# A change to a kernel

A Trainium2 kernel in raw Bass. Each change is traced through the code before it is run; then its result is given, and at the end why.

## The inputs

From the reference program:

~~~python
D_MODEL = 1024
BATCH = 1
SEQ = 256
DEPTH = 2
DEC_BATCH = 1
DEC_SEQ = 64
PAST_LEN = 512
CHUNK = 64
EPS = 1e-6
NEG_INF = -1e30
POOL_WINDOWS = (2, 4, 8, 16)
POOL_GROUPS = 4
POOL_GROUP_DIM = D_MODEL // 8
POOL_WIDTH = POOL_GROUPS * POOL_GROUP_DIM
POOL_HIST = 16 - 1
SWA_HEADS = 8
SWA_KV_HEADS = 2
SWA_HEAD_DIM = 64
SWA_GROUP = SWA_HEADS // SWA_KV_HEADS
SWA_WIDTH = SWA_HEADS * SWA_HEAD_DIM
SWA_KV_WIDTH = SWA_KV_HEADS * SWA_HEAD_DIM
WINDOW = 128
WINDOW_CHUNKS = WINDOW // CHUNK
BAND = WINDOW + CHUNK
NUM_BUCKETS = 32
MAX_DISTANCE = 128
MLA_HEADS = 8
MLA_NOPE_DIM = 64
MLA_ROPE_DIM = 32
MLA_QK_DIM = MLA_NOPE_DIM + MLA_ROPE_DIM
MLA_V_DIM = 64
MLA_Q_LORA = 384
MLA_KV_LORA = 256
MLA_WIDTH = MLA_HEADS * MLA_V_DIM
ROPE_THETA = 10000.0
Q_BLOCK = 128
N_BRANCH = 3
D_FF = -(-8 * D_MODEL // (3 * 256)) * 256
OFF_SWA_Q = POOL_WIDTH
OFF_SWA_K = OFF_SWA_Q + SWA_WIDTH
OFF_SWA_V = OFF_SWA_K + SWA_KV_WIDTH
OFF_MLA_Q = OFF_SWA_V + SWA_KV_WIDTH
~~~

The reference program's inputs, by name, type and shape:

~~~text
x_prompt: float32 [1, 256, 1024]
x_sample: float32 [1, 64, 1024]
cache_mla_latent: float32 [2, 1, 512, 256]
cache_mla_krope: float32 [2, 1, 512, 32]
cache_swa_k: float32 [2, 1, 128, 2, 64]
cache_swa_v: float32 [2, 1, 128, 2, 64]
state_pool: float32 [2, 1, 15, 512]
rel_bias: float32 [32, 8]
norm_mix: float32 [2, 1024]
w_in: float32 [2, 1024, 5024]
pool_w: float32 [2, 4, 128, 128]
pool_scale: float32 [2, 512]
swa_q_norm: float32 [2, 64]
swa_k_norm: float32 [2, 64]
swa_sink: float32 [2, 8]
mla_q_norm: float32 [2, 384]
mla_w_qup: float32 [2, 384, 768]
mla_kv_norm: float32 [2, 256]
mla_w_kvup: float32 [2, 256, 1024]
mla_qk_q_norm: float32 [2, 96]
mla_qk_k_norm: float32 [2, 96]
w_branch_pool: float32 [2, 512, 1024]
w_branch_swa: float32 [2, 512, 1024]
w_branch_mla: float32 [2, 512, 1024]
w_out: float32 [2, 1024, 1024]
norm_ffn: float32 [2, 1024]
w_gate_up: float32 [2, 1024, 5632]
w_down: float32 [2, 2816, 1024]
~~~

## The kernel

This version passes the check below. Parts that the changes do not touch are left out, as marked.

~~~python
import math
from contextlib import ExitStack
import concourse.bass as bass
import numpy as np
from concourse import mybir
F32 = mybir.dt.float32
F32R = mybir.dt.float32r
ALU = mybir.AluOpType
ACT = mybir.ActivationFunctionType
AX = mybir.AxisListType
ds = bass.ds
DEPTH, D, SEQ, DEC, PAST = 2, 1024, 256, 64, 512
T = SEQ + DEC
KC = D // 128
DFF = 2816
FC = DFF // 128
EPS = 1e-6
CHUNK, WINDOW, BAND = 64, 128, 192
MH, QK, NOPE, ROPE = 8, 96, 64, 32
NKEY = SEQ + DEC + PAST
KP = NKEY // 2
SK = (DEC + PAST) // 2
KB = -(-NKEY // 128)
KPART = ((0, 3), (3, KB))
POOLS = (2, 4, 8, 16)
HIST = 15
FULLW = HIST + SEQ + HIST + DEC
MSCALE = 1.0 / math.sqrt(QK)
U_KV, U_KR, U_QL, U_KVK, U_KVV, U_POOL, U_SK, U_SV, U_SQ, U_PW, U_QUP, U_GATE, U_MERGE, U_OUT, U_FFN, U_DOWN = (
    0, 2, 3, 6, 7, 8, 12, 13, 14, 18, 19, 22, 46, 58, 66, 110)
NU = 132
RING = 4
LEAD = 3
T_KV, T_KR, T_QL, T_K, T_V, T_POOL, T_SK, T_SV, T_SQ, T_TV, T_PY, T_Q, T_ATT, T_MERGE, T_FFN = (
    0, 2, 3, 6, 14, 21, 25, 26, 27, 31, 33, 37, 45, 86, 102)
NT = 146
ITEMS, SW_ITEMS = 9, 5
BR_GATES = 12
def gate_unit(g):
    return U_GATE + (g if g < BR_GATES else BR_GATES + 3 * (g - BR_GATES))
def branch_unit(b, r):
    return U_GATE + BR_GATES + 3 * r + 1 + b
def gate_tile(g):
    if g < BR_GATES:
        return T_ATT + g + (0 if g < 2 else (g - 2) // 2)
    return T_ATT + BR_GATES + SW_ITEMS + 6 * (g - BR_GATES)
def branch_tile(b, m):
    return T_ATT + BR_GATES + SW_ITEMS + 6 * (m // 2) + 1 + 2 * b + m % 2
def item_tile(i):
    return T_ATT + (4 + 3 * i if i < SW_ITEMS else BR_GATES + SW_ITEMS + 6 * (i - SW_ITEMS) + 5)
N_KV, N_Q, N_SWK, NNORM = 0, 1, 2, 3
NSTAT = NNORM + 2
C_MIX, C_FFN, C_PS, C_SWQ, C_SWK, C_MQ, C_MKV, C_GQ, C_GK, C_SINK, NPAR = 0, 8, 16, 20, 21, 22, 25, 27, 28, 29, 33
K_ONES, K_BLK, K_ID, K_TAB, K_COR, K_EPS, K_ROW, K_NEG, NCST = 0, 128, 256, 384, 704, 768, 770, 898, 962
VBLK = [(0, 128), (64, 128), (256, 128), (128, 64), (192, 64), (384, 64)]
SWA = [(0, 64, 0, None), (0, 128, 0, None), (0, 192, 0, 3), (64, 192, 1, 4), (256, 192, 2, 5)]
class Signals:
    def __init__(self, sem):
        self.x_in0 = sem("x_in0")
        self.x_in1 = sem("x_in1")
        self.par_in = sem("par_in")
        self.cst_in = sem("cst_in")
        self.rb_in = sem("rb_in")
        self.x_ready = sem("x_ready")
        self.h_high = sem("h_high")
        self.h_ready = sem("h_ready")
        self.sq_ready = sem("sq_ready")
        self.sq_used = sem("sq_used")
        self.rstd_ready = sem("rstd_ready")
        self.cache_lat = sem("cache_lat")
        self.cache_kr = sem("cache_kr")
        self.cache_k = sem("cache_k")
        self.cache_v = sem("cache_v")
        self.cache_hist = sem("cache_hist")
# ... lines 75 to 142 left out
        self.down_full = sem("down_full")
        self.down_used = sem("down_used")
        self.out_lat = sem("out_lat")
        self.out_rest = sem("out_rest")
        self.y_done = sem("y_done")
        self.dve_step = sem("dve_step")
        self.pool_step = sem("pool_step")
def trunk(nc, w_all, x_in, par_in, cst_in, rb_in, oh_in, lat_in, kr_in, swk_in, swv_in, hist_in,
          y_out, lat_out, kr_out, k_out, v_out, pool_out, scratch):
    base = [(nc.sbuf_base + 63) // 64 * 64]
    def at(name, shape, dt, offset):
        return nc.alloc_sbuf_tensor_at(name, shape, dt, offset=offset)
    def size(shape):
        return int(np.prod(shape[1:])) * 4
    def sb(name, shape, dt=F32):
        t = at(name, shape, dt, base[0])
        base[0] += (size(shape) + 31) // 32 * 32
        return t
    X = sb("X", [128, KC, T])
    AH = sb("AH", [128, KC, T], F32R)
    AL = sb("AL", [128, KC, T], F32R)
    raw = sb("raw", [128, RING, 1024])
    WH = sb("WH", [128, RING, 1024], F32R)
    WL = sb("WL", [128, RING, 1024], F32R)
    rstd = sb("rstd", [128, T])
    ssum = sb("ssum", [128, T])
    bias = sb("bias", [128, 4, BAND])
    cst = sb("cst", [128, NCST])
    par = sb("par", [128, DEPTH * NPAR])
    small = sb("small", [128, 32])
    rq = sb("rq", [128, 20])
    rw = sb("rw", [128, 20])
    kgain = sb("kgain", [128, DEPTH])
    sel = sb("sel", [MH, MH], F32R)
    r0 = base[0]
    yPH = sb("yPH", [128, 4, T], F32R)
    yPL = sb("yPL", [128, 4, T], F32R)
    SQ = at("SQ", [128, 4, T], F32, r0)
    krt = at("krt", [128, 3, T], F32, r0 + 4 * T * 4)
    r1 = base[0]
    Kt = sb("Kt", [96, MH, NKEY])
    V = sb("V", [128, 7, 512])
    rQ = base[0]
    Q = sb("Q", [96, MH, T])
    rz = base[0]
    qz = sb("qz", [128, 4, 5, 128])
    Vs = sb("Vs", [128, 6, 128])
    kT = sb("kT", [128, 448])
    qsr = at("qsr", [128, 4, T], F32, rQ)
    kvr = at("kvr", [128, 2, T], F32, rQ)
# ... lines 193 to 195 left out
    BH = at("BH", [128, KC, T], F32R, r1)
    BL = at("BL", [128, KC, T], F32R, r1 + KC * T * 4)
    mt = at("mt", [128, 2, T], F32, r1 + 2 * KC * T * 4)
    msum = at("msum", [128, 2, T], F32, r1 + (2 * KC + 2) * T * 4)
    gm = at("gm", [128, 2, T], F32, r1 + (2 * KC + 4) * T * 4)
    actH = at("actH", [128, FC, T], F32R, r1)
    actL = at("actL", [128, FC, T], F32R, r1 + FC * T * 4)
    r2 = base[0]
    G = sb("G", [128, 16, T])
    yAH = sb("yAH", [128, 8, T], F32R)
    yAL = sb("yAL", [128, 8, T], F32R)
    Ps = sb("Ps", [128, 4, BAND])
    PTs = sb("PTs", [128, 512])
    o = r2
    ckvH = at("ckvH", [128, 2, NKEY], F32R, o)
# ... lines 211 to 243 left out
    psum = nc.alloc_psum_tensor("psum", [128, 8, 512], F32)
    s = Signals(nc.alloc_semaphore)
    raw_ready = [nc.alloc_semaphore(f"raw_ready{i}") for i in range(RING)]
    DVE_STEPS, POOL_STEPS = 40, 10
    def tbank(t):
        return 4 + t % 4
    def col(c, l, rows=slice(0, 128), n=1):
        return par[rows, ds(l * NPAR + c, n)]
    ones = cst[:, K_ONES:K_ONES + 128]
    blk = cst[:, K_BLK:K_BLK + 128]
# ... lines 254 to 260 left out
    def used(l, u):
        if u >= U_DOWN:
            half, i = divmod(u - U_DOWN, FC // 2)
            if i < FC // 2 - 1:
                return s.down_used, l * (FC - 2) + half * (FC // 2 - 1) + i + 1
            return s.down_full, l * KC + 4 * half + 4
        if u >= U_FFN:
            return s.tile_full, l * NT + T_FFN + u - U_FFN + 1
# ... lines 269 to 279 left out
            t = T_Q + (2, 5, 7)[u - U_QUP]
        elif u == U_PW:
            t = T_PY + 3
        elif u >= U_POOL:
            t = T_POOL + u - U_POOL
        else:
            t = T_V + 6 if u == U_KVV else T_K + 7 if u == U_KVK else u
        return s.tile_full, l * NT + t + 1
    ctx = ExitStack()
    block = ctx.enter_context(nc.Block())
    @block.sync
    def _(sp):
        sp.dma_start(par[:], par_in).then_inc(s.par_in, 16)
        sp.dma_start(X[:, 0:4, :], x_in[:, 0:4, :]).then_inc(s.x_in0, 16)
        sp.dma_start(raw[:, 0, :], w_all[0]).then_inc(raw_ready[0], 16)
        sp.dma_start(X[:, 4:8, :], x_in[:, 4:8, :]).then_inc(s.x_in1, 16)
        sp.dma_start(raw[:, 1, :], w_all[1]).then_inc(raw_ready[1], 16)
        for q in range(2, RING):
            sp.dma_start(raw[:, q, :], w_all[q]).then_inc(raw_ready[q], 16)
        sp.dma_start(cst[:], cst_in).then_inc(s.cst_in, 16)
        sp.wait_ge(s.brel_copied, 1)
        sp.dma_start(scratch.rearrange("h (q r) -> h q r", r=257)[:, :, 0:255],
                     brel[:, None, 0:255].to_broadcast([8, 64, 255])).then_inc(s.brel_out, 16)
        sp.wait_ge(s.brel_out, 16)
        for hq in range(2):
            for t in range(4):
                src = scratch[4 * hq + t, 63:63 + 64 * 256].rearrange("(q r) -> q r", q=64)[:, 0:BAND]
                sp.dma_start(bias[hq * 64:hq * 64 + 64, t, :], src).then_inc(s.bias_in, 16)
        with sp.Fori(1, DEPTH * NU // RING) as i:
            for q in range(RING):
                sp.wait_ge(s.split_ready, i * RING + (q - RING + 1))
                sp.dma_start(raw[:, q, :], w_all[ds(i * RING + q, 1)].rearrange("a p n -> (a p) n")) \
                    .then_inc(raw_ready[q], 16)
        for q in range(LEAD):
            sp.wait_ge(s.split_ready, DEPTH * NU - RING + q + 1)
            sp.dma_start(raw[:, q, :], w_all[DEPTH * NU + q]).then_inc(raw_ready[q], 16)
        for h in range(2):
            sp.wait_ge(s.x_ready, 16 * DEPTH + 4 * h + 4)
            sp.dma_start(y_out[:, 4 * h:4 * h + 4, :], X[:, 4 * h:4 * h + 4, :]).then_inc(s.y_done, 16)
        sp.wait_ge(s.y_done, 32)
        sp.wait_ge(s.out_lat, 16 * DEPTH)
        sp.wait_ge(s.out_rest, 7 * 16 * DEPTH)
    @block.tensor
    def _(pe):
        mm = nc.tensor.matmul
        def products(out, slot, c0, cols, high, low, first, last):
            mm(out, WH[:, slot, c0:c0 + cols], high, start=first, stop=False)
            mm(out, WH[:, slot, c0:c0 + cols], low, start=False, stop=False)
            return mm(out, WL[:, slot, c0:c0 + cols], high, start=False, stop=last)
        def open_tile(l, t):
            if t >= 4:
                pe.wait_ge(s.tile_free, l * NT + t - 3)
        def dense(l, u, t):
            open_tile(l, t)
            pe.wait_ge(s.split_ready, l * NU + u + 1)
            out = psum[:, tbank(t), 0:T]
            for k in range(KC):
                last = products(out, u % RING, k * 128, 128, AH[:, k, :], AL[:, k, :], k == 0, k == KC - 1)
            last.then_inc(s.tile_full, 1)
        def two_dense(l, u, banks, ah, al, ready, value, done, between=None):
            for k0, k1 in ((0, KC - 1), (KC - 1, KC)):
                if k1 == KC and between is not None:
                    between()
                for q in range(2):
                    if k0 == 0:
                        pe.wait_ge(s.split_ready, l * NU + u + q + 1)
                    for k in range(k0, k1):
                        if q == 0:
                            pe.wait_ge(ready, value + k + 1)
                        last = products(psum[:, banks[q], 0:T], (u + q) % RING, k * 128, 128, ah[:, k, :], al[:, k, :],
                                        k == 0, k == KC - 1)
                    if k1 == KC:
                        last.then_inc(done, 1)
        def stat_bank(l, idx):
            if idx >= 4:
                pe.wait_ge(s.std_ready, l * NSTAT + idx - 3)
            return idx % 4
        def stat_one(l, n, sem, value, mat, rows, sq, width):
            b = stat_bank(l, n + 1)
            pe.wait_ge(sem, value)
            mm(psum[0:rows, b, 0:width], mat, sq, start=True, stop=True).then_inc(s.stat_full, 1)
        def stat_mix(l, which):
            b = stat_bank(l, 0 if which == 0 else NSTAT - 1)
            pe.wait_ge(s.cst_in, 16)
            pe.wait_ge(s.sq_used, 16 * l + 8 * which + 8)
            mm(psum[:, b, 0:T], ones, ssum[:], start=True, stop=True).then_inc(s.stat_full, 1)
        def stat_k(l, h):
            if h == 0:
                pe.wait_ge(s.std_ready, l * NSTAT + 2)
            for part, (b0, b1) in enumerate(KPART):
                pe.wait_ge(s.sq_k, l * 16 + 2 * h + part + 1)
                for b in range(b0, b1):
                    n = min(128, NKEY - b * 128)
                    last = mm(psum[0:n, 0, b * MH + h:b * MH + h + 1], sqf[0:QK, b * 128:b * 128 + n], ones[0:QK, 0:1],
                              start=True, stop=True)
                last.then_inc(s.k_stat, 1)
        def turn_k(l):
            pe.wait_ge(s.k_recip, l + 1)
            for b in range(KB):
                n = min(128, NKEY - b * 128)
                last = mm(psum[0:MH, 1 + b // 4, (b % 4) * 128:(b % 4) * 128 + n], kin[0:n, b * MH:b * MH + MH],
                          ident[0:n, 0:n], start=True, stop=True)
            last.then_inc(s.k_turned, 1)
        def spread_k(l, e):
            h, j = divmod(e, 2)
            if e == 0:
                pe.wait_ge(s.k_low, 2 * l + 2)
                pe.wait_ge(s.sel_ready, l + 1)
            if e >= 2:
                pe.wait_ge(s.k_applied, 16 * l + e - 1)
            row = sel[:, h:h + 1].to_broadcast([MH, 128])
            mm(psum[:, 1 + j, 0:KP], row, kinH[:, j * KP:(j + 1) * KP], start=True, stop=False)
            mm(psum[:, 1 + j, 0:KP], row, kinL[:, j * KP:(j + 1) * KP], start=False, stop=True) \
                .then_inc(s.k_spread, 1)
# ... lines 394 to 438 left out
        def values(l, i):
# ... lines 440 to 445 left out
            if i < 5:
                _, _, first, second = SWA[i]
                for kv in range(2):
# ... lines 449 to 453 left out
                    last = mm(out, Vs[:, first, rows], p1, start=True, stop=second is None)
                    if second is not None:
                        p2 = qz[0:64, :, i, :].rearrange("k t (a q) -> k a t q", a=2)[:, kv]
                        last = mm(out, Vs[0:64, second, kv * 64:kv * 64 + 64], p2, start=False, stop=True)
            else:
                pe.wait_ge(s.pt_copied_act, 7 * l + i - 1)
                for hq in range(2):
                    h = 2 * (i - 5) + hq
                    rows = slice(hq * 64, hq * 64 + 64)
                    mm(psum[rows, b, 0:256], V[:, 0, h * 64:h * 64 + 64], PTm[:, hq * 384:hq * 384 + 256],
                       start=True, stop=False)
                    mm(psum[rows, b, 128:256], V[:, 1, h * 64:h * 64 + 64], PTm[:, hq * 384 + 256:hq * 384 + 384],
                       start=False, stop=True)
                    for kk in range(5):
                        n = 128 if kk < 4 else 64
# ... lines 469 to 472 left out
        def gate(l, g):
            dense(l, gate_unit(g), gate_tile(g))
        def branch(l, u, t, yh, yl, k0):
            pe.wait_ge(s.split_ready, l * NU + u + 1)
            for m2 in range(2):
                open_tile(l, t + m2)
                for k in range(4):
                    last = products(psum[:, tbank(t + m2), 0:T], u % RING, (4 * m2 + k) * 128, 128,
                                    yh[:, k0 + k, :], yl[:, k0 + k, :], k == 0, k == 3)
                last.then_inc(s.tile_full, 1)
        def ffn_pair(l, j, q0):
            for q in (q0, q0 + 1):
                t = T_FFN + q
                pe.wait_ge(s.tile_free, l * NT + j * 4 + (t - 3))
                pe.wait_ge(s.split_ready, l * NU + j * 4 + (U_FFN + q + 1))
                slot = (U_FFN + q) % RING
                for k in range(KC):
                    last = products(psum[:, tbank(t), 0:T], slot, k * 128, 128, AH[:, k, :], AL[:, k, :],
                                    k == 0, k == KC - 1)
                last.then_inc(s.tile_full, 1)
        pe.wait_ge(s.rb_in, 32)
        mm(psum[0:8, 0, 0:256], rb[:], onehot[:], start=True, stop=True).then_inc(s.brel_mm, 1)
        pe.wait_ge(s.brel_copied, 1)
        with pe.Fori(0, DEPTH) as l:
            two_dense(l, U_KV, (tbank(T_KV), tbank(T_KV + 1)), AH, AL, s.h_ready, 16 * l, s.tile_full,
                      between=lambda: stat_mix(l, 0))
            dense(l, U_KR, T_KR)
            dense(l, U_QL, T_QL)
            b = stat_bank(l, N_KV + 1)
            pe.wait_ge(s.sq_kv, l + 1)
            for m in range(2):
                last = mm(psum[:, b, 0:T], ones, SQ[:, m, :], start=m == 0, stop=m == 1)
            last.then_inc(s.stat_full, 1)
            dense(l, U_QL + 1, T_QL + 1)
            dense(l, U_QL + 2, T_QL + 2)
            pe.wait_ge(s.split_ready, l * NU + U_KVK + 1)
            pe.wait_ge(s.ckv_ready, 2 * l + 2)
            for p in range(4):
                for j in range(2):
# ... lines 512 to 517 left out
                    last.then_inc(s.tile_full, 1)
            pe.wait_ge(s.split_ready, l * NU + U_KVV + 1)
            for kb in range(7):
                t = T_V + kb
# ... lines 522 to 524 left out
                for c in range(2):
# ... lines 526 to 528 left out
                    wl = WL[:, U_KVV % RING, c * 512:c * 512 + 512]
                    mm(out, kh, wh, start=c == 0, stop=False)
                    mm(out, kl, wh, start=False, stop=False)
                    last = mm(out, kh, wl, start=False, stop=c == 1)
                last.then_inc(s.tile_full, 1)
                if kb in (2, 6):
# ... lines 535 to 574 left out
            spread_k(l, 7)
            pe.wait_ge(s.split_ready, l * NU + U_PW + 1)
            for g in range(4):
                t = T_PY + g
# ... lines 579 to 583 left out
            for h in range(MH):
                t = T_Q + h
                open_tile(l, t)
                pe.wait_ge(s.split_ready, l * NU + U_QUP + (3 * h + 2) // 8 + 1)
                for c in range(3):
                    e = 3 * h + c
# ... lines 590 to 627 left out
            for m in range(2, KC):
                if m >= 4:
                    pe.wait_ge(s.x_ready, 16 * l + 8 + m - 3)
                pe.wait_ge(s.split_ready, l * NU + U_OUT + m + 1)
                for k in range(KC):
                    last = products(psum[:, m % 4, 0:T], (U_OUT + m) % RING, k * 128, 128, BH[:, k, :], BL[:, k, :],
# ... lines 634 to 642 left out
            for half in range(2):
                if half == 1:
                    pe.wait_ge(s.tile_free, l * NT + NT)
                for i in range(FC // 2):
                    u = U_DOWN + half * (FC // 2) + i
                    pe.wait_ge(s.split_ready, l * NU + u + 1)
                    for kk in range(2):
                        k = 2 * i + kk
                        if half == 0:
                            pe.wait_ge(s.act_ready, FC * l + k + 1)
                        for m in range(4):
                            last = products(psum[:, 4 * half + m, 0:T], u % RING, (4 * kk + m) * 128, 128,
# ... lines 655 to 660 left out
    def _(act):
        A = nc.scalar.activation
        def high(l, u):
            act.wait_ge(raw_ready[u % RING], (l * (NU // RING) + u // RING + 1) * 16)
            if u >= RING:
                act.wait_ge(*used(l, u - RING))
            nc.scalar.copy(WH[:, u % RING, :], raw[:, u % RING, :]).then_inc(s.high_ready, 1)
        def norm_chunk(l, which, k, high=True, square=True):
            if high:
                act.wait_ge(s.x_ready, 16 * l + 8 * which + k + 1)
                A(AH[:, k, :], X[:, k, :], ACT.Copy, scale=col((C_MIX, C_FFN)[which] + k, l)).then_inc(s.h_high, 1)
            if square:
                if k >= 4:
                    act.wait_ge(s.sq_used, 16 * l + 8 * which + k - 3)
                A(SQ[:, k % 4, :], X[:, k, :], ACT.Square).then_inc(s.sq_ready, 1)
        def window_query(l, t):
            act.wait_ge(s.tile_free, l * NT + T_SQ + t + 1)
            A(SQ[:, t, :], qsr[:, t, :], ACT.Square).then_inc(s.sq_swq, 1)
            if t == 0:
                act.wait_ge(s.qz_zero, l + 1)
            for hq in range(2):
                rows = slice(hq * 64, hq * 64 + 64)
                ins = A(qz[rows, t, :, hq * 64:hq * 64 + 64], qsr[rows, t, :].rearrange("p (c q) -> p c q", c=5),
                        ACT.Copy, scale=col(C_SWQ, l, rows))
            ins.then_inc(s.qz_ready, 1)
        def root(l, n, rows, width, count, e=eps):
            idx = n + 1
            act.wait_ge(s.stat_full, l * NSTAT + idx + 1)
            if n == 0:
                act.wait_ge(s.rstd_ready, 2 * l + 1)
            if n >= 2:
                act.wait_ge(s.stat_applied, l * NNORM + n - 1)
            A(stdk[0:rows, n % 2, 0:width], psum[0:rows, idx % 4, 0:width], ACT.Sqrt, scale=1.0 / count,
              bias=e[0:rows]).then_inc(s.std_ready, 1)
        def square_k(l, h):
            act.wait_ge(s.kcopied, 8 * l + h + 1)
            for part, (b0, b1) in enumerate(KPART):
                if h > 0:
                    act.wait_ge(s.k_stat, 16 * l + 2 * h + part - 1)
                c = slice(b0 * 128, min(b1 * 128, NKEY))
                A(sqf[0:QK, c], Kt[0:QK, h, c], ACT.Square).then_inc(s.sq_k, 1)
        def root_stream(l, which):
            idx = 0 if which == 0 else NSTAT - 1
            act.wait_ge(s.stat_full, l * NSTAT + idx + 1)
            A(stdk[:, 0, 0:T], psum[:, idx % 4, 0:T], ACT.Sqrt, scale=1.0 / D, bias=eps).then_inc(s.std_ready, 1)
        def gate_tanh(l, g):
            act.wait_ge(s.tile_free, l * NT + gate_tile(g) + 1)
            A(G[:, g, :], G[:, g, :], ACT.Tanh, scale=0.5).then_inc(s.gate_ready, 1)
# ... lines 709 to 724 left out
        def turned(l, i):
            if i < 2:
                return
            act.wait_ge(s.pt_full, l * ITEMS + i + 1)
            if i < SW_ITEMS:
                nc.scalar.copy(qz[0:64, :, i, :], psum[0:64, 3, :].rearrange("p (t n) -> p t n", t=4)) \
                    .then_inc(s.pt_copied_act, 1)
                return
            nc.scalar.copy(PTm[:, 768:1280], psum[:, 2, :])
            nc.scalar.copy(PTm[0:64, 1280:1408], psum[0:64, 3, 0:128]).then_inc(s.pt_copied_act, 1)
        def branch_high(l, i):
            act.wait_ge(s.tile_full, l * NT + item_tile(i) + 1)
            if i < 5:
                out = yAH[:, 0:4, i * 64:i * 64 + 64]
                src = psum[:, tbank(item_tile(i)), 0:256].rearrange("p (t q) -> p t q", t=4)
            else:
                out, src = yAH[:, i - 1, :], psum[:, tbank(item_tile(i)), 0:T]
            nc.scalar.copy(out, src).then_inc(s.ya_high, 1)
        def ffn_high(l, j, f_off):
            act.wait_ge(s.fp_ready, l * FC + j * 2 + (f_off + 1))
            A(actH[:, ds(j * 2 + f_off, 1), :].rearrange("p a n -> p (a n)"), fp[:, f_off % 2, :], ACT.Copy,
              scale=0.5).then_inc(s.act_high, 1)
        def ffn_pair(l, j, p, first=False):
            for q in (2 * p, 2 * p + 1):
                if first and q == 0:
                    high(l, U_FFN + LEAD)
                    root_stream(l, 1)
                else:
                    u = U_FFN + q + LEAD
                    act.wait_ge(raw_ready[u % RING], (l * (NU // RING) + j + (u // RING + 1)) * 16)
                    act.wait_ge(s.tile_full, l * NT + j * 4 + (T_FFN + q))
                    nc.scalar.copy(WH[:, u % RING, :], raw[:, u % RING, :]).then_inc(s.high_ready, 1)
                if q == 2 * p:
                    if not (first and p == 0):
                        ffn_high(l, j, p - 1)
                    act.wait_ge(s.tile_free, l * NT + j * 4 + (T_FFN + 2 * p + 1))
                    A(fth[:, p, :], fa[:, p, :], ACT.Tanh, scale=0.5).then_inc(s.th_ready, 1)
        act.dma_start(rb[:], rb_in).then_inc(s.rb_in, 16)
        act.dma_start(onehot[:], oh_in).then_inc(s.rb_in, 16)
        for u in range(LEAD):
            act.wait_ge(raw_ready[u], 16)
            nc.scalar.copy(WH[:, u, :], raw[:, u, :]).then_inc(s.high_ready, 1)
        act.wait_ge(s.par_in, 16)
        with act.Fori(0, DEPTH) as l:
            for k in range(4):
                norm_chunk(l, 0, k, square=False)
            for k in range(4):
                norm_chunk(l, 0, k, high=False)
            for k in range(4, KC):
                norm_chunk(l, 0, k)
            act.wait_ge(s.cst_in, 16)
            nc.scalar.copy(sel[:], ident[0:MH, 0:MH]).then_inc(s.sel_ready, 1)
            lay = lambda a: a[ds(l, 1)]
            act.dma_start(ckv[:, :, T:NKEY], lay(lat_in).rearrange("a p c n -> (a p) c n")).then_inc(s.cache_lat, 16)
            act.dma_start(krT[64:96, T:NKEY], lay(kr_in).rearrange("a p n -> (a p) n")).then_inc(s.cache_kr, 16)
            act.dma_start(full[:, :, HIST + SEQ:2 * HIST + SEQ],
                          lay(hist_in).rearrange("a p g n -> (a p) g n")).then_inc(s.cache_hist, 16)
            act.dma_start(kT[:, 256:384], lay(swk_in).rearrange("a p n -> (a p) n")).then_inc(s.cache_k, 16)
            act.dma_start(vT[:, 256:384], lay(swv_in).rearrange("a p n -> (a p) n")).then_inc(s.cache_v, 16)
            high(l, 3)
            root_stream(l, 0)
            high(l, 4)
            high(l, 5)
            act.wait_ge(s.cache_lat, 16 * l + 16)
            nc.scalar.copy(ckvH[:, :, T:NKEY], ckv[:, :, T:NKEY]).then_inc(s.ckv_cache_high, 1)
            act.wait_ge(s.tile_free, l * NT + T_KV + 2)
            A(SQ[:, 0:2, :], kvr[:], ACT.Square).then_inc(s.sq_kv, 1)
            high(l, 6)
            root(l, N_KV, 128, T, 256)
            act.wait_ge(s.stat_applied, l * NNORM + N_KV + 1)
# ... lines 795 to 797 left out
            act.dma_start(lay(kr_out).rearrange("a p n -> (a p) n"), krT[64:96, 0:T]).then_inc(s.out_rest, 16)
            high(l, 7)
            high(l, 8)
            high(l, 9)
            act.wait_ge(s.tile_free, l * NT + T_QL + 3)
            A(SQ[:, 0:3, :], qlr[:], ACT.Square).then_inc(s.sq_q, 1)
            for e in range(8):
                act.wait_ge(s.tile_full, l * NT + T_K + e + 1)
                nc.scalar.copy(Kt[0:64, 2 * (e // 2) + 1, (e % 2) * KP:(e % 2 + 1) * KP],
                               psum[64:128, tbank(T_K + e), 0:KP]).then_inc(s.k_odd, 1)
            high(l, 10)
            act.wait_ge(s.tile_free, l * NT + T_K + 2)
            square_k(l, 0)
# ... lines 811 to 888 left out
            for i in range(SW_ITEMS):
                high(l, gate_unit(2 + 2 * i) + LEAD)
                if i > 0:
                    gate_tanh(l, 2 * i)
                    gate_tanh(l, 2 * i + 1)
                high(l, gate_unit(3 + 2 * i) + LEAD)
                turned(l, i)
                if i + 1 < SW_ITEMS:
                    softmax_exp(l, i + 1)
                branch_high(l, i)
            for j in range(4):
                i = SW_ITEMS + j
                high(l, gate_unit(BR_GATES + j) + LEAD)
                softmax_exp(l, i)
                if j == 0:
                    gate_tanh(l, BR_GATES - 2)
                    gate_tanh(l, BR_GATES - 1)
                gate_tanh(l, BR_GATES + j)
                high(l, branch_unit(0, j) + LEAD)
                turned(l, i)
                high(l, branch_unit(1, j) + LEAD)
                branch_high(l, i)
            for r in range(4):
                u0, t0 = U_MERGE + 3 * r, T_MERGE + 4 * r
                for q in range(2):
                    high(l, u0 + q + LEAD)
                for q in range(2):
                    act.wait_ge(s.tile_free, l * NT + t0 + q + 1)
                    A(gm[:, q, :], gm[:, q, :], ACT.Tanh, scale=0.5).then_inc(s.gate_ready, 1)
                high(l, u0 + 2 + LEAD)
                for q in range(2):
                    m = 2 * r + q
                    act.wait_ge(s.msum_ready, 8 * l + m + 1)
                    A(BH[:, m, :], msum[:, q, :], ACT.Copy, scale=0.5).then_inc(s.m_high, 1)
            for m in range(KC):
                high(l, U_OUT + m + LEAD)
                if m > 0:
                    norm_chunk(l, 1, m - 1)
            norm_chunk(l, 1, 7)
            ffn_pair(l, 0, 0, first=True)
            ffn_pair(l, 0, 1)
            with act.Fori(1, FC // 2) as j:
                ffn_pair(l, j, 0)
                ffn_pair(l, j, 1)
            ffn_high(l, FC // 2 - 1, 1)
            for u in range(U_DOWN, NU):
                high(l, u + LEAD)
    @block.vector
    def _(dve):
        v = nc.vector
        TT, STT = v.tensor_tensor, v.scalar_tensor_tensor
        step = [0]
        def link(l, ins):
            ins.then_inc(s.dve_step, 1)
            step[0] += 1
            dve.wait_ge(s.dve_step, l * DVE_STEPS + step[0])
        def low(l, u):
            dve.wait_ge(s.high_ready, l * NU + u + 1)
            TT(WL[:, u % RING, :], raw[:, u % RING, :], WH[:, u % RING, :].bitcast(F32), ALU.subtract) \
                .then_inc(s.split_ready, 1)
        def full_tile(l, t):
            dve.wait_ge(s.tile_full, l * NT + t + 1)
            return psum[:, tbank(t), :]
        def scaled(l, t, out):
            p = full_tile(l, t)
            TT(out, p[:, 0:T], rstd[:], ALU.mult).then_inc(s.tile_free, 1)
        def norm_low(l, which, k):
            dve.wait_ge(s.h_high, 16 * l + 8 * which + k + 1)
            STT(AL[:, k, :], X[:, k, :], col((C_MIX, C_FFN)[which] + k, l), AH[:, k, :].bitcast(F32),
                ALU.mult, ALU.subtract).then_inc(s.h_ready, 1)
        def stream_rstd(l, which):
            dve.wait_ge(s.std_ready, l * NSTAT + (1 if which == 0 else NSTAT))
            v.reciprocal(rstd[:], stdk[:, 0, 0:T]).then_inc(s.rstd_ready, 1)
            dve.wait_ge(s.rstd_ready, 2 * l + which + 1)
        def recip(l, n, rows, width):
            dve.wait_ge(s.std_ready, l * NSTAT + n + 2)
            r = stdk[0:rows, n % 2, 0:width]
            link(l, v.reciprocal(r, r))
            return r
        def apply_k(l, e):
            h, j = divmod(e, 2)
            dve.wait_ge(s.k_spread, 16 * l + e + 1)
            k = Kt[0:QK, h, j * KP:(j + 1) * KP]
            STT(k, k, kgain[0:QK, ds(l, 1)], psum[0:QK, 1 + j, 0:KP], ALU.mult, ALU.mult).then_inc(s.k_applied, 1)
        def merged_low(l, m):
            dve.wait_ge(s.m_high, 8 * l + m + 1)
            STT(BL[:, m, :], msum[:, m % 2, :], 0.5, BH[:, m, :].bitcast(F32), ALU.mult, ALU.subtract) \
                .then_inc(s.m_ready, 1)
        def branch_low(l, i):
            t = item_tile(i)
            dve.wait_ge(s.ya_high, l * ITEMS + i + 1)
            if i < 5:
                yh, yl = yAH[:, 0:4, i * 64:i * 64 + 64], yAL[:, 0:4, i * 64:i * 64 + 64]
                src = psum[:, tbank(t), 0:256].rearrange("p (t q) -> p t q", t=4)
            else:
                yh, yl, src = yAH[:, i - 1, :], yAL[:, i - 1, :], psum[:, tbank(t), 0:T]
            TT(yl, src, yh.bitcast(F32), ALU.subtract).then_inc(s.tile_free, 1)
        def gate_out(l, g):
            p = full_tile(l, gate_tile(g))
            TT(G[:, g, :], p[:, 0:T], rstd[:], ALU.mult).then_inc(s.tile_free, 1)
        def softmax_start(l, i):
            dve.wait_ge(s.s_full, l * ITEMS + i + 1)
            if i < 5:
                nk = SWA[i][1]
                sink = col(C_SINK, l, n=4)
                P = Ps[:, :, 0:nk]
# ... lines 995 to 1008 left out
        def softmax_end(l, i):
            dve.wait_ge(s.p_ready, l * ITEMS + i + 1)
            if i < 5:
                nk = SWA[i][1]
                P = Ps[:, :, 0:nk]
# ... lines 1014 to 1016 left out
                link(l, v.reciprocal(small[:, 20:24], small[:, 20:24]))
                TT(P, P, small[:, 20:24, None].to_broadcast([128, 4, nk]), ALU.mult).then_inc(s.p_norm, 1)
                return
            link(l, v.reciprocal(small[:, 16:21], small[:, 8:13]))
# ... lines 1021 to 1023 left out
        def turned(l, i):
            dve.wait_ge(s.pt_full, l * ITEMS + i + 1)
            if i < 5:
                ins = v.tensor_copy(PTs[:], psum[:, 2, :])
            else:
                ins = v.tensor_copy(PTm[:, 0:768].rearrange("p (a n) -> p a n", a=2), psum[:, 0:2, 0:384])
            ins.then_inc(s.pt_copied, 1)
        def branch_out(l, b, m):
            p = full_tile(l, branch_tile(b, m))
            dve.wait_ge(s.gate_ready, 24 * l + 8 * b + m + 1)
            G_ = G[:, 8 * b + m, :]
            STT(G_, G_, 1.0, p[:, 0:T], ALU.add, ALU.mult).then_inc(s.tile_free, 1)
        def ffn_product(l, j, f_off):
            p = f_off % 2
            dve.wait_ge(s.ab_ready, l * FC + j * 2 + (f_off + 1))
            dve.wait_ge(s.th_ready, l * FC + j * 2 + (f_off + 1))
            STT(fp[:, p, :], fth[:, p, :], 1.0, fab[:, p, :], ALU.add, ALU.mult).then_inc(s.fp_ready, 1)
        def ffn_low(l, j, f_off):
            dve.wait_ge(s.fp_ready, l * FC + j * 2 + (f_off + 1))
            dve.wait_ge(s.act_high, l * FC + j * 2 + (f_off + 1))
            STT(actL[:, ds(j * 2 + f_off, 1), :].rearrange("p a n -> p (a n)"), fp[:, f_off % 2, :], 0.5,
                actH[:, ds(j * 2 + f_off, 1), :].rearrange("p a n -> p (a n)").bitcast(F32),
                ALU.mult, ALU.subtract).then_inc(s.act_ready, 1)
        def ffn_pair(l, j, p, first=False):
            before = not (first and p == 0)
            if before:
                ffn_product(l, j, p - 1)
            for q, out in ((2 * p, fa), (2 * p + 1, fb)):
                u = U_FFN + q + LEAD
                dve.wait_ge(s.high_ready, l * NU + j * 4 + (u + 1))
                TT(WL[:, u % RING, :], raw[:, u % RING, :], WH[:, u % RING, :].bitcast(F32), ALU.subtract) \
                    .then_inc(s.split_ready, 1)
                if first and q == 0:
                    stream_rstd(l, 1)
                dve.wait_ge(s.tile_full, l * NT + j * 4 + (T_FFN + q + 1))
                TT(out[:, p, :], psum[:, tbank(T_FFN + q), 0:T], rstd[:], ALU.mult).then_inc(s.tile_free, 1)
                if q == 2 * p and before:
                    ffn_low(l, j, p - 1)
        dve.wait_ge(s.brel_mm, 1)
        v.tensor_copy(brel[:], psum[0:8, 0, 0:256]).then_inc(s.brel_copied, 1)
        dve.wait_ge(s.x_in0, 16)
        for k in range(KC):
            if k == 4:
                dve.wait_ge(s.x_in1, 16)
            v.tensor_copy(X[:, k, :], X[:, k, :]).then_inc(s.x_ready, 1)
        for u in range(LEAD):
            dve.wait_ge(s.high_ready, u + 1)
            TT(WL[:, u, :], raw[:, u, :], WH[:, u, :].bitcast(F32), ALU.subtract).then_inc(s.split_ready, 1)
        dve.wait_ge(s.par_in, 16)
        for e in range(DEPTH):
            TT(kgain[0:QK, e:e + 1], par[0:QK, e * NPAR + C_GK:e * NPAR + C_GK + 1],
               par[0:QK, e * NPAR + C_GQ:e * NPAR + C_GQ + 1], ALU.mult).then_inc(s.gains, 1)
        dve.wait_ge(s.gains, DEPTH)
        with dve.Fori(0, DEPTH) as l:
            step[0] = 0
            for k in range(KC):
                norm_low(l, 0, k)
            low(l, 3)
            stream_rstd(l, 0)
            low(l, 4)
            scaled(l, T_KV, kvr[:, 0, :])
            scaled(l, T_KV + 1, kvr[:, 1, :])
            low(l, 5)
            dve.wait_ge(s.cst_in, 16)
            p = full_tile(l, T_KR)
            TT(krt[64:128, 0, :], p[64:128, 0:T], rstd[64:128], ALU.mult).then_inc(s.tile_free, 1)
            dve.wait_ge(s.tile_free, l * NT + T_KR + 1)
            TT(krt[64:96, 1, :], krt[64:96, 0, :], tab[64:96], ALU.mult)
# ... lines 1092 to 1205 left out
            for j in range(4):
# ... lines 1207 to 1215 left out
                branch_low(l, i)
            dve.wait_ge(s.split_ready, l * NU + U_MERGE + LEAD)
            for r in range(4):
                u0, t0 = U_MERGE + 3 * r, T_MERGE + 4 * r
                for q in range(2):
                    low(l, u0 + q + LEAD)
                    scaled(l, t0 + q, gm[:, q, :])
                    if r > 0:
                        merged_low(l, 2 * r - 2 + q)
                low(l, u0 + 2 + LEAD)
                for q in range(2):
                    p = full_tile(l, t0 + 2 + q)
# ... lines 1228 to 1231 left out
            for m in range(KC):
                low(l, U_OUT + m + LEAD)
                if m > 0:
                    norm_low(l, 1, m - 1)
                dve.wait_ge(s.wo_full, 8 * l + m + 1)
                TT(X[:, m, :], psum[:, m % 4, 0:T], X[:, m, :], ALU.add).then_inc(s.x_ready, 1)
                dve.wait_ge(s.x_ready, 16 * l + 8 + m + 1)
            norm_low(l, 1, 7)
            ffn_pair(l, 0, 0, first=True)
            ffn_pair(l, 0, 1)
            with dve.Fori(1, FC // 2) as j:
                ffn_pair(l, j, 0)
                ffn_pair(l, j, 1)
            ffn_product(l, FC // 2 - 1, 1)
            ffn_low(l, FC // 2 - 1, 1)
            for half in range(2):
                for i in range(FC // 2):
                    low(l, U_DOWN + half * (FC // 2) + i + LEAD)
                for m in range(4):
                    k = 4 * half + m
                    dve.wait_ge(s.down_full, 8 * l + k + 1)
                    TT(X[:, k, :], psum[:, k, 0:T], X[:, k, :], ALU.add).then_inc(s.x_ready, 1)
            assert step[0] == DVE_STEPS, ("DVE_STEPS", step[0])
    @block.gpsimd
    def _(pool):
        g_ = nc.gpsimd
        step = [0]
        def link(l, ins):
            ins.then_inc(s.pool_step, 1)
            step[0] += 1
            pool.wait_ge(s.pool_step, l * POOL_STEPS + step[0])
        def sum_squares(l, which):
            c = 16 * l + 8 * which
            for k in range(1, KC):
                pool.wait_ge(s.sq_ready, c + k + 1)
                if k == 1:
                    g_.tensor_tensor(ssum[:], SQ[:, 0, :], SQ[:, 1, :], ALU.add).then_inc(s.sq_used, 2)
                else:
                    pool.wait_ge(s.sq_used, c + k)
                    g_.tensor_tensor(ssum[:], ssum[:], SQ[:, k % 4, :], ALU.add).then_inc(s.sq_used, 1)
        def low(l, u):
            pool.wait_ge(s.high_ready, l * NU + u + 1)
            g_.tensor_tensor(WL[:, u % RING, :], raw[:, u % RING, :], WH[:, u % RING, :].bitcast(F32), ALU.subtract) \
                .then_inc(s.split_ready, 1)
        def ab(l, j, p):
            pool.wait_ge(s.tile_free, l * NT + j * 4 + (T_FFN + 2 * p + 2))
            g_.tensor_tensor(fab[:, p, :], fa[:, p, :], fb[:, p, :], ALU.mult).then_inc(s.ab_ready, 1)
        with pool.Fori(0, DEPTH) as l:
            step[0] = 0
            sum_squares(l, 0)
            g_.memset(full[:, :, 0:HIST], 0.0).then_inc(s.hist_zero, 1)
            g_.memset(qz[:], 0.0).then_inc(s.qz_zero, 1)
            pool.wait_ge(s.split_ready, l * NU + U_KVK)
            low(l, U_KVK)
            pool.wait_ge(s.qz_zero, l + 1)
            pool.wait_ge(s.kr_ready, l + 1)
            pool.wait_ge(s.cache_kr, 16 * l + 16)
            one_row = cst[64:96, K_ONES:K_ONES + 1].to_broadcast([32, NKEY])
            for h in range(MH):
                if h % 2 == 0:
                    pool.wait_ge(s.split_ready, l * NU + U_KVV + h // 2)
                g_.tensor_tensor(Kt[64:96, h, :], krT[64:96, :], one_row, ALU.mult).then_inc(s.kcopied, 1)
                if h % 2 == 1:
# ... lines 1295 to 1299 left out
            for g in range(10):
                low(l, U_POOL + g + LEAD)
                if g >= 4:
                    continue
# ... lines 1304 to 1315 left out
            for u in range(U_PW, gate_unit(BR_GATES)):
                low(l, u + LEAD)
            for j in range(4):
                for u in range(3):
                    low(l, gate_unit(BR_GATES + j) + u + LEAD)
                for m in (2 * j, 2 * j + 1):
                    pool.wait_ge(s.tile_free, l * NT + branch_tile(1, m) + 1)
                    g_.tensor_tensor(G[:, m, :], G[:, m, :], G[:, 8 + m, :], ALU.add).then_inc(s.gsum_ready, 1)
            for m in range(KC):
                pool.wait_ge(s.tile_free, l * NT + T_MERGE + 4 * (m // 2) + 2 + m % 2 + 1)
                pool.wait_ge(s.gsum_ready, 8 * l + m + 1)
                if m >= 2:
                    pool.wait_ge(s.m_ready, 8 * l + m - 1)
                g_.tensor_tensor(msum[:, m % 2, :], mt[:, m % 2, :], G[:, m, :], ALU.add).then_inc(s.msum_ready, 1)
            sum_squares(l, 1)
            ab(l, 0, 0)
            ab(l, 0, 1)
            with pool.Fori(1, FC // 2) as j:
                ab(l, j, 0)
                ab(l, j, 1)
            assert step[0] == POOL_STEPS, ("POOL_STEPS", step[0])
    ctx.close()
def kernel(x_prompt, x_sample, cache_mla_latent, cache_mla_krope, cache_swa_k, cache_swa_v,
           state_pool, rel_bias, norm_mix, w_in, pool_w, pool_scale, swa_q_norm, swa_k_norm,
           swa_sink, mla_q_norm, mla_w_qup, mla_kv_norm, mla_w_kvup, mla_qk_q_norm, mla_qk_k_norm,
           w_branch_pool, w_branch_swa, w_branch_mla, w_out, norm_ffn, w_gate_up, w_down):
    import concourse.bacc as bacc
    from concourse.bass_utils import run_bass_kernel_spmd
    a32 = lambda a: np.asarray(a, np.float32)
    def tiles(w):
        k, m = w.shape
        return w.reshape(k // 128, 128, m // 128, 128).transpose(2, 0, 1, 3)
    def units(ts):
        n = -(-len(ts) // 8)
        out = np.zeros((8 * n, 128, 128), np.float32)
        out[:len(ts)] = ts
        return out.reshape(n, 8, 128, 128).transpose(0, 2, 1, 3).reshape(n, 128, 1024)
    def by_m(w):
        return units(tiles(w).reshape(-1, 128, 128))
# ... lines 1355 to 1357 left out
    stream = []
    for l in range(DEPTH):
        wi = a32(w_in)[l]
        part = [wi[:, off[i]:off[i + 1]] for i in range(8)]
# ... lines 1362 to 1370 left out
        gates = by_m(w_g)
        br = lambda b, r: units(np.concatenate([tb[b][2 * r], tb[b][2 * r + 1]]))
        mixed = [gates[:BR_GATES]]
        for r in range(4):
            mixed += [gates[BR_GATES + r:BR_GATES + r + 1], br(0, r), br(1, r)]
        for r in range(4):
            mixed += [gates[16 + 2 * r:18 + 2 * r], br(2, r)]
        gu = np.stack([by_m(wg), by_m(wu)], axis=1).reshape(2 * FC, 128, 1024)
        down = tiles(a32(w_down)[l]).reshape(2, 4, FC, 128, 128).transpose(0, 2, 1, 3, 4).reshape(-1, 128, 128)
        stream += [by_m(w_kv), by_m(kr2), by_m(w_ql), by_m(kup),
# ... lines 1381 to 1386 left out
    def cols(g):
        return a32(g).reshape(-1, 128).T
    par = np.zeros((128, DEPTH, NPAR), np.float32)
    for l in range(DEPTH):
# ... lines 1391 to 1393 left out
        par[:, l, C_SWQ] = np.tile(a32(swa_q_norm[l]), 2)
        par[:, l, C_SWK] = np.tile(a32(swa_k_norm[l]), 2)
# ... lines 1396 to 1442 left out
    args = [nc.dram_tensor(k, a.shape, F32, kind="ExternalInput").ap() for k, a in arrays.items()]
    args += [nc.dram_tensor(k, shape, F32, kind="ExternalOutput").ap() for k, shape in outs.items()]
    args.append(nc.dram_tensor("scratch", (8, 64 * 257), F32, kind="Internal").ap())
# ... lines 1446 to 1457 left out
~~~

## The check

Each version is built for the chip and then run in the instruction-level simulator with its race detector on. The run must end, and the outputs must be finite and agree with the reference within bounds. A version can fail by a data race, a semaphore race, a deadlock, NaN or inf, wrong values, a read of memory that it has not written, or a refusal by the build. The simulator fills memory that was never written with NaN and refuses most reads of bytes that still belong to an earlier tile.

## Change 1, to the kernel above

~~~diff
--- before.py
+++ after.py
@@ -59,6 +59,7 @@
         self.x_in0 = sem("x_in0")
         self.x_in1 = sem("x_in1")
         self.par_in = sem("par_in")
+        self.par_pad = sem("par_pad")
         self.cst_in = sem("cst_in")
         self.rb_in = sem("rb_in")
         self.x_ready = sem("x_ready")
@@ -168,7 +169,7 @@
     ssum = sb("ssum", [128, T])
     bias = sb("bias", [128, 4, BAND])
     cst = sb("cst", [128, NCST])
-    par = sb("par", [128, DEPTH * NPAR])
+    par = sb("par", [128, (DEPTH + 1) * NPAR])
     small = sb("small", [128, 32])
     rq = sb("rq", [128, 20])
     rw = sb("rw", [128, 20])
@@ -289,7 +290,7 @@
     block = ctx.enter_context(nc.Block())
     @block.sync
     def _(sp):
-        sp.dma_start(par[:], par_in).then_inc(s.par_in, 16)
+        sp.dma_start(par[:, 0:DEPTH * NPAR], par_in).then_inc(s.par_in, 16)
         sp.dma_start(X[:, 0:4, :], x_in[:, 0:4, :]).then_inc(s.x_in0, 16)
         sp.dma_start(raw[:, 0, :], w_all[0]).then_inc(raw_ready[0], 16)
         sp.dma_start(X[:, 4:8, :], x_in[:, 4:8, :]).then_inc(s.x_in1, 16)
@@ -313,10 +314,10 @@
         for q in range(LEAD):
             sp.wait_ge(s.split_ready, DEPTH * NU - RING + q + 1)
             sp.dma_start(raw[:, q, :], w_all[DEPTH * NU + q]).then_inc(raw_ready[q], 16)
-        for h in range(2):
-            sp.wait_ge(s.x_ready, 16 * DEPTH + 4 * h + 4)
-            sp.dma_start(y_out[:, 4 * h:4 * h + 4, :], X[:, 4 * h:4 * h + 4, :]).then_inc(s.y_done, 16)
-        sp.wait_ge(s.y_done, 32)
+        for k in range(KC):
+            sp.wait_ge(s.x_ready, 16 * DEPTH + k + 1)
+            sp.dma_start(y_out[:, k:k + 1, :], X[:, k:k + 1, :]).then_inc(s.y_done, 16)
+        sp.wait_ge(s.y_done, 16 * KC)
         sp.wait_ge(s.out_lat, 16 * DEPTH)
         sp.wait_ge(s.out_rest, 7 * 16 * DEPTH)
     @block.tensor
@@ -336,12 +337,15 @@
             for k in range(KC):
                 last = products(out, u % RING, k * 128, 128, AH[:, k, :], AL[:, k, :], k == 0, k == KC - 1)
             last.then_inc(s.tile_full, 1)
-        def two_dense(l, u, banks, ah, al, ready, value, done, between=None):
-            for k0, k1 in ((0, KC - 1), (KC - 1, KC)):
+        def two_dense(l, u, banks, ah, al, ready, value, done, between=None, cuts=(0, KC - 1, KC),
+                      summed=None):
+            for k0, k1 in zip(cuts, cuts[1:]):
                 if k1 == KC and between is not None:
                     between()
                 for q in range(2):
                     if k0 == 0:
+                        if summed is not None:
+                            pe.wait_ge(s.x_ready, summed + q + 1)
                         pe.wait_ge(s.split_ready, l * NU + u + q + 1)
                     for k in range(k0, k1):
                         if q == 0:
@@ -495,7 +499,7 @@
         pe.wait_ge(s.brel_copied, 1)
         with pe.Fori(0, DEPTH) as l:
             two_dense(l, U_KV, (tbank(T_KV), tbank(T_KV + 1)), AH, AL, s.h_ready, 16 * l, s.tile_full,
-                      between=lambda: stat_mix(l, 0))
+                      between=lambda: stat_mix(l, 0), cuts=(0, 4, KC - 1, KC), summed=16 * l + 4)
             dense(l, U_KR, T_KR)
             dense(l, U_QL, T_QL)
             b = stat_bank(l, N_KV + 1)
@@ -765,11 +769,11 @@
             act.wait_ge(raw_ready[u], 16)
             nc.scalar.copy(WH[:, u, :], raw[:, u, :]).then_inc(s.high_ready, 1)
         act.wait_ge(s.par_in, 16)
+        for k in range(4):
+            norm_chunk(0, 0, k, square=False)
+        for k in range(4):
+            norm_chunk(0, 0, k, high=False)
         with act.Fori(0, DEPTH) as l:
-            for k in range(4):
-                norm_chunk(l, 0, k, square=False)
-            for k in range(4):
-                norm_chunk(l, 0, k, high=False)
             for k in range(4, KC):
                 norm_chunk(l, 0, k)
             act.wait_ge(s.cst_in, 16)
@@ -931,8 +935,10 @@
                 ffn_pair(l, j, 0)
                 ffn_pair(l, j, 1)
             ffn_high(l, FC // 2 - 1, 1)
-            for u in range(U_DOWN, NU):
-                high(l, u + LEAD)
+            for i in range(FC):
+                high(l, U_DOWN + i + LEAD)
+                if FC // 2 < i <= FC // 2 + 4:
+                    norm_chunk(l + 1, 0, i - FC // 2 - 1)
     @block.vector
     def _(dve):
         v = nc.vector
@@ -1069,14 +1075,17 @@
         for u in range(LEAD):
             dve.wait_ge(s.high_ready, u + 1)
             TT(WL[:, u, :], raw[:, u, :], WH[:, u, :].bitcast(F32), ALU.subtract).then_inc(s.split_ready, 1)
+        v.memset(par[:, DEPTH * NPAR:(DEPTH + 1) * NPAR], 0.0).then_inc(s.par_pad, 1)
         dve.wait_ge(s.par_in, 16)
         for e in range(DEPTH):
             TT(kgain[0:QK, e:e + 1], par[0:QK, e * NPAR + C_GK:e * NPAR + C_GK + 1],
                par[0:QK, e * NPAR + C_GQ:e * NPAR + C_GQ + 1], ALU.mult).then_inc(s.gains, 1)
         dve.wait_ge(s.gains, DEPTH)
+        for k in range(4):
+            norm_low(0, 0, k)
         with dve.Fori(0, DEPTH) as l:
             step[0] = 0
-            for k in range(KC):
+            for k in range(4, KC):
                 norm_low(l, 0, k)
             low(l, 3)
             stream_rstd(l, 0)
@@ -1247,6 +1256,8 @@
             for half in range(2):
                 for i in range(FC // 2):
                     low(l, U_DOWN + half * (FC // 2) + i + LEAD)
+                    if half == 1 and 2 <= i < 6:
+                        norm_low(l + 1, 0, i - 2)
                 for m in range(4):
                     k = 4 * half + m
                     dve.wait_ge(s.down_full, 8 * l + k + 1)
@@ -1260,9 +1271,9 @@
             ins.then_inc(s.pool_step, 1)
             step[0] += 1
             pool.wait_ge(s.pool_step, l * POOL_STEPS + step[0])
-        def sum_squares(l, which):
+        def sum_squares(l, which, k0=1, k1=KC):
             c = 16 * l + 8 * which
-            for k in range(1, KC):
+            for k in range(k0, k1):
                 pool.wait_ge(s.sq_ready, c + k + 1)
                 if k == 1:
                     g_.tensor_tensor(ssum[:], SQ[:, 0, :], SQ[:, 1, :], ALU.add).then_inc(s.sq_used, 2)
@@ -1276,9 +1287,10 @@
         def ab(l, j, p):
             pool.wait_ge(s.tile_free, l * NT + j * 4 + (T_FFN + 2 * p + 2))
             g_.tensor_tensor(fab[:, p, :], fa[:, p, :], fb[:, p, :], ALU.mult).then_inc(s.ab_ready, 1)
+        sum_squares(0, 0, 1, 4)
         with pool.Fori(0, DEPTH) as l:
             step[0] = 0
-            sum_squares(l, 0)
+            sum_squares(l, 0, 4)
             g_.memset(full[:, :, 0:HIST], 0.0).then_inc(s.hist_zero, 1)
             g_.memset(qz[:], 0.0).then_inc(s.qz_zero, 1)
             pool.wait_ge(s.split_ready, l * NU + U_KVK)
@@ -1333,6 +1345,7 @@
             with pool.Fori(1, FC // 2) as j:
                 ab(l, j, 0)
                 ab(l, j, 1)
+            sum_squares(l + 1, 0, 1, 4)
             assert step[0] == POOL_STEPS, ("POOL_STEPS", step[0])
     ctx.close()
 def kernel(x_prompt, x_sample, cache_mla_latent, cache_mla_krope, cache_swa_k, cache_swa_v,
~~~

### Trace

1. The diff, hunk by hunk.
   - `Signals`: new semaphore `par_pad`.
   - `par` grows from 66 to 99 columns; the `par_in` DMA writes columns 0:66.
   - SP: eight output DMAs, one per chunk of `X`, each waiting on `x_ready`, with `y_done` total 128.
   - PE: `two_dense` gets `cuts` and `summed`; the `U_KV` call uses cuts 0, 4, 7, 8 and waits on `x_ready`.
   - ACT: `norm_chunk` 0..3 (`AH`, `SQ`) leaves the loop top for a prologue and for the down phase, as layer l+1.
   - DVE: `par_pad` memset; `norm_low` 0..3 (`AL`) moves the same way.
   - Pool: `sum_squares` is split at k=4 (`ssum`, `sq_used`).

2. Space. The growth is 264→288 bytes becoming 396→416, so 128.
   - `X`, `AH`, `AL` 30720; `raw`, `WH`, `WL` 49152; sum 79872.
   - `rstd`, `ssum` 2560; `bias` 3072; `cst` 3872; sum 89376.
   - `par` 416, `small` 128, `rq` and `rw` 192, `kgain` and `sel` 64; sum 90176.
   - `yPH`, `yPL` 10240 gives 100416. `Kt` 26624, `V` 14336, `Q` 10240, `qz` 10240, `Vs` 3072, `kT` 1792 gives 166720.
   - `G` 20480, `yAH`, `yAL` 20480, `Ps` 3072, `PTs` 2048 gives 212800.

   The Trainium skill's SBUF page gives about 208 KiB usable, 212992 bytes. That leaves 192 bytes for `nc.sbuf_base` and for overlays in left-out lines. The base value is not printed, so a small risk remains.

3. The padding columns. Does the last pass read unwritten bytes? At l=1, `col(k, 2)` reads columns 66..69. `v.memset(par[:, 66:99], 0.0)` writes them, disjoint from the DMA's 0:66. Nothing waits on `par_pad`. However, DVE then runs the `kgain` operations and `dve.wait_ge(s.gains, DEPTH)`. The skill's TensorE page calls the DVE queue strict FIFO, and the waited operation is younger than the memset. ACT reads these columns only after `x_ready` reaches 33, raised by much later DVE adds. The operands become X·0, finite, and no matmul uses the resulting `AH`.

4. `x_ready` numbers. The prologue gives 8, the out phase of layer l gives 16l+9..16l+16, the down phase 16l+17..16l+24. `norm_chunk(l + 1, 0, k)` waits for 16l+16+k+1, exactly the down add of chunk k. At l=0, k=0 this is 17; at l=1, k=3 it is 36. SP waits for 33..40, and the last add gives 40. No later instruction writes `X`, and `y_done` is awaited only at its full 128.

5. Can the new ACT placement deadlock? `11 < i <= 15` gives chunks 0..3 at i=12..15.
   - Chunk 0 needs the first add of half 0. DVE reaches it after lows through unit U_DOWN+13, whose high is ACT's i=10.
   - `down_full` 8l+4 needs PE units through U_DOWN+10 only, already split.
   - DVE half 1, i=2 lows unit U_DOWN+16, ACT's i=13, then `norm_low` 0 needs the chunk made at i=12. At i=5 it lows ACT's i=16 unit, then takes chunk 3, made at i=15.

   ACT's i=12 high waits for `down_used` of PE half 1, i=0; its unit is U_DOWN+11, split long before. Every dependency points backward, and the 22 highs are the same units as before.

6. Are `AH` and `AL` overwritten under a reader? The FFN matmuls read them. The down matmuls follow in PE order, and the skill states that matmuls complete in program order. `x_ready` 16l+17 follows `down_full`, hence follows all FFN reads. DVE's own reads of `AH` in `norm_low(l,1,*)` also precede those adds.

7. `SQ` and `ssum`. Chunks 0..3 have no `sq_used` wait. The old contents are squares 4..7 of the FFN norm, read by Pool. ACT already ran `root_stream(l, 1)`, whose `stat_full` comes from the matmul behind `sq_used` 16l+16. That same matmul read `ssum`, so Pool's new write, behind a later `sq_ready`, is ordered too. `SQ` overlays `yPH`, whose branch readers are older PE work. FFN temporaries, wherever placed, are finished once every `act_ready` is met.

8. Pool counts. With c=16(l+1): k=1 adds 2, k=2 waits for c+2, k=3 waits for c+3, ending at c+4. Next iteration k=4 waits for c+4, which also covers the GpSimd-to-GpSimd dependence on `ssum`; k=7 ends at c+8. ACT chunk 4 waits for c+1, already reachable. For layer 0 the prologue does the same with c=0. After l=1 the surplus has no waiter. `h_high`, `h_ready` and `sq_ready` keep their old order and totals.

9. PSUM. `h_ready` for chunk 0 can now arrive before DVE drains half 1 from banks 4..7. Does PE overwrite bank 4 or 5? The `U_KV` tiles use 4 and 5. The new `pe.wait_ge(s.x_ready, summed + q + 1)` asks for 16l+5 and 16l+6. In layer 1 these are 21 and 22, the adds of chunks 4 and 5 that read exactly banks 4 and 5. At l=0 the prologue's 8 satisfies both.
   - Bank 6 (`T_KR`) starts after `h_ready` 16l+8, from DVE operations behind all adds.
   - `stat_mix` writes bank 0 after all squares, hence after the add that read bank 0.

10. The cuts. Segments 0..3, 4..6, 7 visit each k once per bank. `start` is true only at k=0 and `stop` only at k=7, and the open groups sit in different banks. `between` and the `done` increments occur only in the last segment. Every other caller keeps the old default cuts.

11. `X` reads against later writes: layer l+1's out adds lie behind `stat_full` and the whole layer, so the moved reads are complete. Prologue chunks follow `par_in` and `x_ready`; `norm_low(0,0,k)` follows `par_in` on DVE too. `split_ready` handover between DVE and Pool is untouched.

12. Weighing. No hazard stayed open. The riskiest new access is the early `U_KV` write to PSUM banks 4 and 5, closed by the `summed` wait. The remaining doubts are the narrow SBUF margin and `par_pad`, which is only covered through FIFO order. The forecast is a pass.

Verdict before the run: it passes the check (chance of passing: 86 in 100).

### Result

The version passed the check. It also gave the right result on a Trainium2 chip.

## Why change 1 passed

A near version failed with a data race:

~~~text
PsumBankConflict: PSUM bank conflict (core 0): PE WRITE(psum) and the earlier DVE READ(psum) both use PSUM bank 4, partitions 0-31, and nothing orders them: the earlier instruction is DVE instruction #509 and engine PE is only synchronized with DVE instructions through #506.
Prior Instruction I-6815 : DVE TensorTensor wait:S[down_full]>=R[DVE_tmp_5465] out=[dt.float32@X_49_set+1280:[[2560, 128], [1, 320]]] in=[dt.float32@psum_set+2048:[[4096, 128], [1, 320]], dt.float32@X_49_set+1280:[[2560, 128], [1, 320]]] op=AluOpType.add  update:S[x_ready]++1
[cut]
~~~

From that version to this one:

~~~diff
--- before.py
+++ after.py
@@ -338,5 +338,6 @@
                 last = products(out, u % RING, k * 128, 128, AH[:, k, :], AL[:, k, :], k == 0, k == KC - 1)
             last.then_inc(s.tile_full, 1)
-        def two_dense(l, u, banks, ah, al, ready, value, done, between=None, cuts=(0, KC - 1, KC)):
+        def two_dense(l, u, banks, ah, al, ready, value, done, between=None, cuts=(0, KC - 1, KC),
+                      summed=None):
             for k0, k1 in zip(cuts, cuts[1:]):
                 if k1 == KC and between is not None:
@@ -344,4 +345,6 @@
                 for q in range(2):
                     if k0 == 0:
+                        if summed is not None:
+                            pe.wait_ge(s.x_ready, summed + q + 1)
                         pe.wait_ge(s.split_ready, l * NU + u + q + 1)
                     for k in range(k0, k1):
@@ -497,5 +500,5 @@
         with pe.Fori(0, DEPTH) as l:
             two_dense(l, U_KV, (tbank(T_KV), tbank(T_KV + 1)), AH, AL, s.h_ready, 16 * l, s.tile_full,
-                      between=lambda: stat_mix(l, 0), cuts=(0, 4, KC - 1, KC))
+                      between=lambda: stat_mix(l, 0), cuts=(0, 4, KC - 1, KC), summed=16 * l + 4)
             dense(l, U_KR, T_KR)
             dense(l, U_QL, T_QL)
~~~

The place most likely to break is the start of layer 1. DVE now issues `norm_low(l + 1, 0, i - 2)` during half 1, before the adds of chunks 4 to 7. `h_ready` can therefore let PE begin `U_KV`, whose tiles use banks 4 and 5, while those adds still have to read the same banks. In the original kernel every `norm_low` of the next layer stood behind all eight adds on DVE, so `h_ready` covered the drains.

The line that restores the order is `pe.wait_ge(s.x_ready, summed + q + 1)` with `summed=16 * l + 4`. For l=1 it asks for 21 and 22. Layer 0's down adds raise `x_ready` to 17 + k, so these values are exactly chunks 4 and 5, the readers of banks 4 and 5.

The near version lacks only this wait. Its message names a PE write and a DVE `add` reading `psum_set+2048` and `X_49_set+1280`. With 512 elements per bank and 320 per chunk, that is bank 4 and chunk 4. PE was synchronized only through #506, the add was #509.

The deciding rule, no unordered accesses by two engines to one bank and quadrant, is in the message and in the Trainium skill's PSUM page.

The trace in hindsight. The forecast was right. Step 9 decided it: it asked whether PE could overwrite bank 4 or 5 and closed that with the recounted values 21 and 22. One statement is false: step 8 says that `h_high`, `h_ready` and `sq_ready` keep their old totals. The prologue adds four increments to each and every layer still adds 16, so each ends at 36 instead of 32. The order is unchanged and nothing outside the hoisted last pass waits for the surplus, whose increments meet the waits inside it, so the verdict is not affected. The byte total of 212800, the `sq_used` counts and the unit numbers of step 5 recount correctly. Step 7's FFN temporaries, "wherever placed", and step 10's "other caller" rest on left-out lines. The pass settles the SBUF margin for this build. It also shows that `par_pad`, which nothing waits on, draws no complaint; the chip run gave right results too.

To carry over. When work for the next layer is hoisted ahead of the adds that drain PSUM, check whether the semaphore that starts the next matmuls still implies each drain of the banks they write, and count any added wait against the exact add that reads each bank.
